# A change to a kernel

A Trainium2 kernel in Tile. Each change is traced through the code before it is run; then its result is given, and at the end why.

## The inputs

From the reference program:

~~~python
D_MODEL = 1024
BATCH = 1
SEQ = 2048
DEPTH = 1
D_MIX = D_MODEL
CONV_CH = D_MIX // 2
CONV_WIDTH = 31
FOX_HEADS = 8
FOX_HEAD_DIM = 64
FOX_WIDTH = FOX_HEADS * FOX_HEAD_DIM
Q_BLOCK = 128
N_MEM = 256
MEM_HEADS = 4
MEM_HEAD_DIM = 128
MEM_INNER = MEM_HEADS * MEM_HEAD_DIM
D_FF = 4 * D_MODEL
EPS = 1e-6
NEG_INF = -1e30
IN_COLS = 2 * CONV_CH + 3 * FOX_WIDTH + FOX_HEADS
kernel_name = "hymba_conformer_fox_sandwich_memory"
_drawn_inputs = setup_inputs
def setup_inputs(seed: int = 0) -> dict:
    key = jax.random.key(seed)
    ks = jax.random.split(key, 24)
    nrm = lambda k, shape, fan_in: jax.random.normal(k, shape, jnp.float32) * (fan_in ** -0.5)
    gain = lambda k, shape: 1.0 + 0.05 * jax.random.normal(k, shape, jnp.float32)
    small = lambda k, shape: 0.02 * jax.random.normal(k, shape, jnp.float32)
    L = DEPTH
    return {
        "x": jax.random.normal(ks[0], (BATCH, SEQ, D_MODEL), jnp.float32),
        "mem": jax.random.normal(ks[1], (BATCH, N_MEM, D_MODEL), jnp.float32),
        "norm_mix_pre": gain(ks[2], (L, D_MODEL)),
        "norm_mix_post": gain(ks[3], (L, D_MODEL)),
        "w_in": nrm(ks[4], (L, D_MODEL, IN_COLS), D_MODEL),
        "b_forget": jax.random.uniform(ks[5], (L, FOX_HEADS), jnp.float32, 1.0, 5.0),
        "conv_w": nrm(ks[6], (L, CONV_WIDTH, CONV_CH), CONV_WIDTH),
        "conv_b": small(ks[7], (L, CONV_CH)),
        "conv_ln_g": gain(ks[8], (L, CONV_CH)),
        "conv_ln_b": small(ks[9], (L, CONV_CH)),
        "w_out": nrm(ks[10], (L, D_MIX, D_MODEL), D_MIX),
        "norm_mem_pre": gain(ks[11], (L, D_MODEL)),
        "norm_mem_post": gain(ks[12], (L, D_MODEL)),
        "norm_memkv": gain(ks[13], (L, D_MODEL)),
        "w_mq": nrm(ks[14], (L, D_MODEL, MEM_INNER), D_MODEL),
        "w_mk": nrm(ks[15], (L, D_MODEL, MEM_INNER), D_MODEL),
        "w_mv": nrm(ks[16], (L, D_MODEL, MEM_INNER), D_MODEL),
        "w_mo": nrm(ks[17], (L, MEM_INNER, D_MODEL), MEM_INNER),
        "norm_mlp_pre": gain(ks[18], (L, D_MODEL)),
        "norm_mlp_post": gain(ks[19], (L, D_MODEL)),
        "w_up": nrm(ks[20], (L, D_MODEL, D_FF), D_MODEL),
        "w_down": nrm(ks[21], (L, D_FF, D_MODEL), D_FF),
    }
def setup_inputs(seed=0):
    import zlib
    import numpy as np
    out = dict(_drawn_inputs(seed))
    spreads = {}
    factors = {'conv_ln_b': 4.148}
    for name, (base, spread) in spreads.items():
        noise = np.random.default_rng([zlib.crc32(name.encode()), seed]).standard_normal(out[name].shape)
        drawn = base * np.exp(spread * noise) if base else spread * noise
        out[name] = __import__('jax').numpy.asarray(drawn.astype(out[name].dtype))
    for name, factor in factors.items():
        out[name] = (out[name] * factor).astype(out[name].dtype)
    return out
~~~

## The kernel

This version passes the check below. Parts that the changes do not touch are left out, as marked.

~~~python
from contextlib import ExitStack, contextmanager
import numpy as np
import concourse.bass as bass
import concourse.tile as tile
from concourse import mybir
from concourse._compat import with_exitstack
from concourse.masks import make_identity
F32 = mybir.dt.float32
F32R = mybir.dt.float32r
AF = mybir.ActivationFunctionType
ALU = mybir.AluOpType
AX = mybir.AxisListType
PSUM = bass.MemoryType.PSUM
DRAM = bass.MemoryType.DRAM
P = 128
S = 2048
D = 1024
KT = D // P
TC = 512
NCH = S // TC
HALF = 1024
NH = 8
DH = 64
CONV = 31
PAD = CONV - 1
CCH = 512
NMEM = 256
MH = 4
DFF = 4096
EPS = 1e-6
NEG = -1e30
# ... lines 32 to 46 stand in the diff
    pinned = False
    def __init__(self, tc, engine):
        self.tc, self.engine = tc, engine
    def __getattr__(self, name):
        op = getattr(self.engine, name)
        def issue(*args, **kw):
            ins = op(*args, **kw)
# ... lines 54 to 57 left out
class Trunk:
    def __init__(self, ctx, tc, ins, out):
# ... lines 60 to 67 left out
        self.sb = pool("sb")
        self.pp = pool("ps", space=PSUM)
        self.dr = pool("dr", space=DRAM)
    def _t(self, pool, shape, dt, tag, bufs, name):
        self.n += 1
        return pool.tile(shape, dt, name=f"{name}_{self.n}", tag=tag, bufs=bufs)
    def tile(self, tag, shape, dt=F32, name="t"):
        return self._t(self.sb, shape, dt, tag, BUFS[tag], name)
    def ps(self, tag, shape=(P, TC)):
        return self._t(self.pp, list(shape), F32, tag, BUFS[tag], tag)
    def st(self, shape, dt=F32, name="st"):
        return self._t(self.sb, shape, dt, "st", 12, name)
    def dram(self, shape, dt=F32, name="d"):
        self.n += 1
        return self.dr.tile(shape, dt, name=f"{name}_{self.n}", tag=f"{name}_{self.n}")
# ... lines 83 to 88 left out
    def load(self, dst, src):
        self.nc.gpsimd.dma_start(dst, src)
    def store(self, dst, src):
        self.nc.sync.dma_start(dst, src)
    def add(self, out, a, b):
        self.v.tensor_tensor(out=out, in0=a, in1=b, op=ALU.add)
    def mul(self, out, a, b):
        self.v.tensor_tensor(out=out, in0=a, in1=b, op=ALU.mult)
    def split(self, hi, lo, x):
        self.a.copy(hi, x)
        self.v.tensor_tensor(out=lo, in0=x, in1=hi.bitcast(F32), op=ALU.subtract)
    def scaled_split(self, hi, lo, x, s):
        self.a.activation(hi, x, AF.Copy, scale=s)
        self.v.scalar_tensor_tensor(
            out=lo, in0=x, scalar=s, in1=hi.bitcast(F32), op0=ALU.mult, op1=ALU.subtract)
    def weight(self, src, shape, into=None, g=MAIN):
        with self.ahead(SCHED["hw"]):
            raw = self.tile("wr", [P] + shape, F32, "wr")
            self.nc.sync.dma_start(raw, src)
            if into is None:
# ... lines 109 to 111 left out
            self.split(hi, lo, raw)
        return hi, lo
    def wtiles(self, src, g=MAIN):
        wh, wl = self.weight(src, [KT, P], g=g)
        return [(wh[:, k], wl[:, k]) for k in range(KT)]
    def mm3(self, ps, lhs, rhs, first=True, last=True):
        mm = self.nc.tensor.matmul
        n = len(lhs)
        for j, ((ah, al), (bh, bl)) in enumerate(zip(lhs, rhs)):
# ... lines 121 to 123 left out
    def square_sum(self, ss, x, first, tag):
# ... lines 125 to 129 left out
        self.add(ss, ss, sq)
    def token_mean(self, ss, mean):
        n = ss.shape[1] // P
        ps = self.ps("stat")
# ... lines 134 to 136 left out
    def token_rstd(self, ss, mean):
        n = ss.shape[1] // P
        r = self.st([P, 4], name="rstd")[:, :n]
        self.a.activation(r, self.token_mean(ss, mean), AF.Sqrt, bias=self.eps, scale=1.0)
        self.v.reciprocal(r, r)
        return r
    def spread(self, r):
        n = r.shape[1]
        ps = self.ps("stat")
        for t in range(n):
            self.nc.tensor.matmul(ps[:, t * P : (t + 1) * P], r[:, t : t + 1].to_broadcast([P, P]), self.ident,
# ... lines 148 to 150 left out
    def ktiles(hl):
        his, los = hl
        return [(his[k // 4][:, k % 4], los[k // 4][:, k % 4]) for k in range(KT)]
    def pair8(self, w, name, tags):
        ts = [self.tile(tag, [P, 4, w], F32R, name) for tag in tags]
        return ts[0::2], ts[1::2]
# ... lines 157 to 164 stand in the diff
        self.v.memset(self.mean_d, 1.0 / D)
        self.v.memset(self.mean_c, 1.0 / CCH)
        self.eps = ct([P, 1], "eps")
        self.v.memset(self.eps, EPS)
        self.a.activation(self.st([P, 1], name="warm"), self.eps, AF.Sqrt)
        self.g = ct([P, 7, KT], "gains")
        self.cw = ct([P, 4, CONV], "convw")
        self.cvec = ct([P, 3, 4], "cvec")
# ... lines 173 to 183 stand in the diff
        self.d_k = [[self.dram([2, 2, DH, HALF], name="dk") for _ in range(2)] for _ in range(4)]
        self.d_q = [[self.dram([2, 2, DH + 2, TC], name="dq") for _ in range(NCH)] for _ in range(4)]
# ... lines 186 to 191 stand in the diff
        self.d_x1 = [self.dram([P, KT, TC], name="dx1") for _ in range(NCH)]
        self.d_x2 = [self.dram([P, KT, TC], name="dx2") for _ in range(NCH)]
    def setup_late(self):
        nc, i = self.nc, self.i
        self.load(self.cw, i["conv_w"])
        self.load(self.cvec, i["cvec"])
        self.load(self.bf, i["b_forget"])
        z = self.tile("vs", [P, PAD], name="zpad")
        self.v.memset(z, 0.0)
        for t in range(4):
            self.store(self.d_u[t][:, :PAD], z)
        one = self.tile("mu", [NH, 2 * TC], name="one")
        self.v.memset(one, 1.0)
        for h in range(2):
            self.load(self.d_kx[h][:, 2], one[:, :HALF])
        for t in range(4):
            for c in range(NCH):
                self.load(self.d_q[t][c][:, :, DH:].rearrange("e l o t -> (e l) o t"),
                          one[:4].rearrange("p (o t) -> p o t", o=2))
        self.v.memset(self.wf.bitcast(F32), 0.0)
        raw = self.tile("vs", [P, KT, NH], name="wfraw")
        self.load(raw, i["w_f"])
        yield 1
        self.a.copy(self.wf[:, :, 0:NH], raw)
        self.v.tensor_tensor(out=self.wf[:, :, 32 : 32 + NH], in0=raw,
                                in1=self.wf[:, :, 0:NH].bitcast(F32), op=ALU.subtract)
    def mem_load(self):
        m = self.tile("bk", [P, KT, NMEM], name="mem")
        self.load(m, self.i["mem"].rearrange("k p t -> p k t"))
        return m[:, :4], m[:, 4:]
    def x_load(self, c, dma, tag, parts=2):
        xs = [self.tile(tag, [P, 4, TC], name="x") for _ in range(2)]
        n = KT // parts
        for k in range(0, KT, n):
            dma(xs[k // 4][:, k % 4 : k % 4 + n],
                self.i["x"][k : k + n, :, c * TC : (c + 1) * TC].rearrange("k p t -> p k t"))
        return xs
    def normed(self, xs, g, w, stag, out=None, tags=None):
        ss = self.tile(stag, [P, w], name="nss")
        for k in range(KT):
            self.square_sum(ss, xs[k // 4][:, k % 4], k == 0, stag)
# ... lines 233 to 237 left out
        sp = self.halves(out, xs, w, tags) if tags else iter(())
        for k in range(KT):
            x = xs[k // 4][:, k % 4]
# ... lines 241 to 246 left out
        for _ in sp:
            pass
    def halves(self, out, xs, w, tags):
        hl = self.pair8(w, "h", tags)
        out.extend(self.ktiles(hl))
        for k in range(0, KT, 2):
            sl = slice(k % 4, k % 4 + 2)
            self.split(hl[0][k // 4][:, sl], hl[1][k // 4][:, sl], xs[k // 4][:, sl])
            yield 1.2
    def memory(self):
# ... lines 257 to 260 left out
        mk = self.tile("bk", [P, MH, 2, NMEM], F32R, name="mk")
        for h in range(MH):
            w = self.wtiles(i["w_mk"][h], SIDE)
            ps = self.ps("pt")
# ... lines 265 to 268 left out
        mv = self.tile("bk", [P, 2, 2, MH * P], F32R, name="mv")
        pss = [self.ps("sc") for _ in range(2)]
        for q in range(4):
            wh, wl = self.weight(i["w_mv"][q], [2, MH * P], g=SIDE)
            for t in range(2):
                sl = slice(t * P, (t + 1) * P)
# ... lines 275 to 281 left out
    def mix_in(self, h, ht, late, after):
# ... lines 283 to 298 left out
        for b in range(2):
            wv = []
            for q in range(2):
                wv.append([self.tile("mu", [P, 4, 256], F32R, name="wv") for _ in range(2)])
                self.weight(i["w_v"][b, q], [4, 256], wv[q])
            wk = [(wv[k // 4][0][:, k % 4], wv[k // 4][1][:, k % 4]) for k in range(KT)]
            for t in range(8):
                sl = slice((t % 4) * P, (t % 4 + 1) * P)
                ps = self.ps("mm")
                self.mm3(ps[:, :256], [(a[:, sl], bb[:, sl]) for a, bb in ht[t // 4]], wk)
                v = self.tile("ms", [P, 4, 2, DH], F32R, name="v")
                pv = ps[:, :256].rearrange("p (h d) -> p h d", d=DH)
# ... lines 311 to 325 left out
            ps = self.ps("mm")
            self.mm3(ps, wg, ht[j])
            sig = self.tile("ms", [P, TC], name="sig")
            self.a.activation(sig, ps, AF.Sigmoid)
            yield 5.2
            ps = self.ps("mm")
# ... lines 332 to 342 left out
            ps = self.ps("mm")
            self.mm3(ps, w, ht[j])
            yield 5.1
            o = self.tile("mu", [P, 2, TC], F32R, name="qk")
# ... lines 347 to 371 left out
    def conv_norm(self, a, tag):
# ... lines 373 to 377 left out
        mu = self.ps("stat")
        self.nc.tensor.matmul(mu, self.ones[:, 0:1].to_broadcast([P, P]), tot, start=True, stop=True)
        ss = self.tile(tag, [P, TC], name="lss")
        for t in range(4):
            self.v.scalar_tensor_tensor(out=a[:, t], in0=mu, scalar=-1.0 / CCH, in1=a[:, t],
                                        op0=ALU.mult, op1=ALU.add)
# ... lines 384 to 388 left out
        for t in range(4):
            self.mul(a[:, t], a[:, t], r)
            self.a.activation(a[:, t], a[:, t], AF.Silu, bias=self.cvec[:, 2, t : t + 1],
                              scale=self.cvec[:, 1, t : t + 1])
            yield SCHED["y4"]
    def gate(self, h, ht):
        nc = self.nc
        W = HALF
        z, e, u, ln = [self.tile("mu", [NH, W], name="gate") for _ in range(4)]
        for j in range(2):
            ps = self.ps("mm")
            for k in range(KT):
                xh, xl = ht[j][k]
                nc.tensor.matmul(ps[: 32 + NH], self.wf[:, k], xh, start=k == 0, stop=False)
                nc.tensor.matmul(ps[: 32 + NH], self.wf[:, k], xl, start=False, stop=k == KT - 1)
            sl = slice(j * TC, (j + 1) * TC)
            self.a.copy(e[:, sl], ps[32 : 32 + NH])
            self.v.scalar_tensor_tensor(
                out=z[:, sl], in0=ps[:NH], scalar=self.bf, in1=e[:, sl], op0=ALU.add, op1=ALU.add)
            yield 3.5
        self.a.activation(e, z, AF.Abs)
        self.a.activation(e, e, AF.Exp, scale=-1.0)
        self.v.tensor_scalar(out=u, in0=e, scalar1=1.0, scalar2=None, op0=ALU.add)
        self.v.scalar_tensor_tensor(out=e, in0=u, scalar=-1.0, in1=e, op0=ALU.add, op1=ALU.subtract)
        self.a.activation(ln, u, AF.Ln)
        self.v.reciprocal(u, u)
        self.mul(e, e, u)
        self.v.tensor_tensor(out=ln, in0=ln, in1=e, op=ALU.subtract)
        self.v.tensor_scalar(out=z, in0=z, scalar1=0.0, scalar2=None, op0=ALU.min)
        self.v.tensor_tensor(out=ln, in0=ln, in1=z, op=ALU.subtract)
        self.v.tensor_tensor_scan(
            out=u, data0=self.ones[:NH, 0:1].to_broadcast([NH, W]), data1=ln,
            initial=0.0 if h == 0 else self.carry, op0=ALU.mult, op1=ALU.add)
        if h == 0:
            self.a.copy(self.carry, u[:, W - 1 : W])
        self.split(e.bitcast(F32R), z.bitcast(F32R), u)
        self.store(self.d_kx[h][:, 0], e)
        self.store(self.d_kx[h][:, 1], z)
    def attend(self, c):
        nc = self.nc
        peaks, sums = [], []
        for hd in range(NH):
            T = {}
# ... lines 432 to 457 stand in the diff
            yield g, w, slice(g * HALF, g * HALF + w)
    def peaks(self, c, hd, T):
        nc = self.nc
        t, e = hd // 2, hd % 2
        L = TC * (c + 1)
        T["kb"] = kb = self.tile("bk", [P, L], F32R, name="kb")
        for g, w, sl in self.halves_of(L):
            self.load(kb[:DH, sl], self.d_k[t][g][e, 0, :, :w])
            self.load(kb[DH : DH + 3, sl], self.d_kx[g][hd, :, :w])
        q1 = self.tile("bq", [P, TC], F32R, name="q1")
        self.load(q1[: DH + 2], self.d_q[t][c][e, 0])
        mx = self.st([P, 4, 4], name="mx")
        for t4 in range(4):
            Lt = c * TC + (t4 + 1) * P
            for n, k0 in enumerate(range(0, Lt, TC)):
                w = min(TC, Lt - k0)
                ps = self.ps("sc")
                nc.tensor.matmul(ps[:, :w], q1[: DH + 2, t4 * P : (t4 + 1) * P], kb[: DH + 2, k0 : k0 + w],
                                 start=True, stop=True)
                if k0 + w == Lt:
                    self.v.tensor_tensor_reduce(
                        out=ps[:, :w], in0=ps[:, :w], in1=self.mask[:, TC - w :], op0=ALU.add, op1=ALU.max,
                        scale=1.0, scalar=-3e38, accum_out=mx[:, t4, n : n + 1])
                else:
                    self.v.tensor_reduce(mx[:, t4, n : n + 1], ps, axis=AX.X, op=ALU.max)
                yield 0.23 * w / TC
            if t4 == 1:
                T["ka"] = ka = self.tile("bk", [P, L], F32R, name="ka")
                T["v"] = v = self.tile("bk", [P, L // P, P], F32R, name="vv")
                T["q"] = q = self.tile("bu", [P, 2, TC], F32R, name="q")
                for g, w, sl in self.halves_of(L):
                    self.load(ka[:, sl], self.d_k[t][g][e, :, :, :w].rearrange("l d t -> (l d) t"))
                    self.load(v[:, 8 * g : 8 * g + w // P], self.d_v[g][hd, :, : w // P])
                for r in range(2):
                    self.load(q[r * DH : (r + 1) * DH, 0], self.d_q[t][c][e, 0, :DH])
                self.load(q[: DH + 2, 1], self.d_q[t][c][e, 1])
        nm = self.st([P, 4], name="nm")
        self.v.tensor_reduce(nm, mx[:, :, : c + 1], axis=AX.X, op=ALU.max, negate=True)
        ps = self.ps("stat")
        nc.tensor.transpose(ps[:4, :P], nm, self.ident)
        mr = self.tile("row", [4, P], F32R, name="mr")
        self.a.copy(mr, ps[:4, :P])
        self.store(self.d_m[c][hd], mr.bitcast(F32))
        self.load(T["q"][DH + 2 : DH + 3, 1], self.d_m[c][hd].rearrange("a b -> (a b)")[None])
    def values(self, c, hd, T):
        nc = self.nc
        e = hd % 2
# ... lines 505 to 550 stand in the diff
    def residual(self, ys, ss, xs, dst):
        r = self.token_rstd(ss, self.mean_d)
        yield 1.5
        r = self.spread(r)
        yield 1
        for k in range(KT):
            y = ys[k // 2][:, k % 2]
            self.mul(y, y, r)
            self.add(y, y, xs[k // 4][:, k % 4])
# ... lines 560 to 577 stand in the diff
                          self.d_rs[c].rearrange("(t e) n -> e t n", e=2)[e : e + 1, 2 * b : 2 * b + 2]
                          .to_broadcast([DH, 2, TC]))
        yield 1
# ... lines 581 to 593 stand in the diff
            ps = self.ps(g["ps"])
            self.mm3(ps, w, kt)
            self.take_y(ps, ys, f, self.g[:, 1], ss, g["s"])
            yield 5.2
        xs = self.x_load(c, self.load, g["k"])
        yield from self.residual(ys, ss, xs, self.d_x1[c])
        h2 = self.pair8(TC, "h2", [g["k"]] * 4)
        s2 = self.tile(g["s"], [P, TC], name="s2s")
        for k in range(KT):
            x = ys[k // 2][:, k % 2]
            self.scaled_split(h2[0][k // 4][:, k % 4], h2[1][k // 4][:, k % 4], x, self.g[:, 2, k : k + 1])
            self.square_sum(s2, x, k == 0, g["s"])
            yield SCHED["y2"]
        sc = self.token_rstd(s2, self.mean_d)
        self.v.tensor_scalar(out=sc, in0=sc, scalar1=float(P) ** -0.5, scalar2=None, op0=ALU.mult)
        yield from self.cross(c, h2, sc, g)
# ... lines 610 to 622 stand in the diff
            self.split(*q2[f], ps)
            yield 5.2
        mk = self.tile(g["k"], [P, MH, 2, NMEM], F32R, name="mk2")
        self.load(mk, self.d_mk)
        mv = self.tile(g["k"], [P, 2, 2, MH * P], F32R, name="mv2")
        self.load(mv, self.d_mv)
        o2 = [self.tile(g["k"], [P, 2, 2, TC], F32R, name="mo") for _ in range(2)]
        os = []
        pend = None
        for hd in range(MH + 1):
            if hd < MH:
                qh, ql = q2[hd]
                p = self.tile(g["u"], [P, 4, NMEM], name="mp")
                rsum = self.st([P, 4], name="rsum")
                for a in range(2):
                    ps = self.ps(g["ps"])
                    for b in range(2):
                        qsl = slice((2 * a + b) * P, (2 * a + b + 1) * P)
                        self.mm3(ps[:, b * NMEM : (b + 1) * NMEM], [(qh[:, qsl], ql[:, qsl])],
                                 [(mk[:, hd, 0], mk[:, hd, 1])])
                    mx = self.st([P, 2], name="mmx")
                    self.v.tensor_reduce(mx, ps.rearrange("p (b m) -> p b m", b=2), axis=AX.X, op=ALU.max)
                    self.v.scalar_tensor_tensor(out=mx, in0=mx, scalar=-1.0, in1=sc[:, 2 * a : 2 * a + 2],
                                                   op0=ALU.mult, op1=ALU.mult)
                    for b in range(2):
                        t = 2 * a + b
                        self.a.activation(p[:, t], ps[:, b * NMEM : (b + 1) * NMEM], AF.Exp,
                                             bias=mx[:, b : b + 1], scale=sc[:, t : t + 1],
                                             accum_out=rsum[:, t : t + 1])
                    yield 0.7
                self.v.reciprocal(rsum, rsum)
# ... lines 654 to 657 left out
            if pend is not None:
                pp, ph = pend
                pts = []
                for m in range(2):
                    ps = self.ps(g["tp"])
                    for t in range(4):
                        nc.tensor.transpose(ps[:, t * P : (t + 1) * P], pp[:, t, m * P : (m + 1) * P], self.ident)
                    pt = self.tile(g["u2"], [P, 2, TC], F32R, name="mpt")
                    self.split(pt[:, 0], pt[:, 1], ps)
                    pts.append((pt[:, 0], pt[:, 1]))
                    yield 0.6
                ps = self.ps(g["pv"])
                dsl = slice(ph * P, (ph + 1) * P)
                self.mm3(ps, [(mv[:, m, 0, dsl], mv[:, m, 1, dsl]) for m in range(2)], pts)
                o = o2[ph // 2][:, ph % 2]
                self.split(o[:, 0], o[:, 1], ps)
                os.append((o[:, 0], o[:, 1]))
# ... lines 675 to 681 stand in the diff
            self.load(xs[b], self.d_x1[c][:, 4 * b : 4 * b + 4])
        for f2 in range(4):
            wh, wl = self.weight(i["w_mo"][f2], [2, MH, P], g=g)
            for e in range(2):
                f = 2 * f2 + e
                ps = self.ps(g["ps"])
                self.mm3(ps, [(wh[:, e, k], wl[:, e, k]) for k in range(MH)], os)
                self.take_y(ps, ys, f, self.g[:, 4], ss, g["s"])
                yield 2.6
        yield from self.residual(ys, ss, xs, self.d_x2[c])
        self.x2[c] = ys
    def mlp_prep(self, c):
        nc = self.nc
        xs = self.x2[c]
        hl = self.pair8(TC, "h3", ["mk"] * 4)
        ss = self.tile("ms", [P, TC], name="ss3")
        for k in range(KT):
            x = xs[k // 2][:, k % 2]
            self.scaled_split(hl[0][k // 4][:, k % 4], hl[1][k // 4][:, k % 4], x, self.g[:, 5, k : k + 1])
            self.square_sum(ss, x, k == 0, "ms")
            yield 1.3
        r4 = self.tile("row", [P, 4], name="r2")
        self.v.tensor_scalar(out=r4, in0=self.token_mean(ss, self.mean_d), scalar1=EPS, scalar2=None, op0=ALU.add)
        self.v.reciprocal(r4, r4)
        self.h3[c] = (self.ktiles(hl), r4)
        self.kept = self.x2.pop(c)
    def mlp(self, c, before=(), ahead=()):
        nc, i = self.nc, self.i
        before, ahead = iter(before), iter(ahead)
        ht, r4 = self.h3.pop(c)
        ys = [self.tile("mk", [P, 4, TC], name="yacc") for _ in range(2)]
        ssy = r2 = None
        def up(f):
            hid = self.tile("mu", [P, 2, TC], F32R, name="hid")
            w = self.wtiles(i["w_up"][f])
            ps = self.ps("mm")
            self.mm3(ps, w, ht)
            r = self.tile("ms", [P, TC], name="relu")
            self.a.activation(r, ps, AF.Relu)
            self.a.activation(r, r, AF.Square)
            self.split(hid[:, 0], hid[:, 1], r)
# ... lines 723 to 725 left out
        for f in range(5):
            hids.append(up(f))
            next(before, None)
            next(before, None)
            yield 5.2
        for _ in before:
            pass
        for blk in range(nb):
            cur, hids = hids[:4], hids[4:]
            if blk == nb - 1 and c == NCH - 1:
                yield from self.finale(c, cur, ys, r4)
                return
            if blk == nb - 1:
                r2 = self.tile("ms", [P, TC], name="r2b")
                self.a.copy(r2, self.spread(r4))
                ssy = self.tile("ms", [P, TC], name="ssy")
            for o2 in range(4):
                wh, wl = self.weight(i["w_down"][blk, o2], [2, 4, P])
                for e in range(2):
                    o = 2 * o2 + e
                    ps = self.ps("mm")
                    self.mm3(ps, [(wh[:, e, k], wl[:, e, k]) for k in range(4)], cur)
                    y = ys[o // 4][:, o % 4]
                    if blk == 0:
                        self.a.copy(y, ps)
                    else:
                        self.add(y, ps, y)
                    if blk == nb - 1:
                        self.mul(y, y, r2)
                        self.square_sum(ssy, y, o == 0, "ms")
                if blk == nb - 1:
                    for _ in range(3):
                        next(ahead, None)
                yield 5.2
            for f in range(4 * blk + 5, min(4 * blk + 9, DFF // P)):
                hids.append(up(f))
                yield 5.2
        for _ in ahead:
            pass
        self.fin[c] = (ys, ssy)
    def finale(self, c, cur, ys, r4):
        ws = []
        for o2 in range(4):
            w = self.tile("bk", [P, 2, 2, 4, P], F32R, name="wlast")
            ws.append(self.weight(self.i["w_down"][DFF // 512 - 1, o2], [2, 4, P], (w[:, 0], w[:, 1])))
        r2 = self.tile("ms", [P, TC], name="r2b")
        self.a.copy(r2, self.spread(r4))
        def out(sl, ssy):
            r = self.spread(self.token_rstd(ssy, self.mean_d))
            yield
            for f in range(KT):
                y = ys[f // 4][:, f % 4, sl]
                self.v.scalar_tensor_tensor(out=y, in0=y, scalar=self.g[:, 6, f : f + 1], in1=r,
                                            op0=ALU.mult, op1=ALU.mult)
                self.add(y, y, self.kept[f // 2][:, f % 2, sl])
                if f % 2:
                    dst = self.out[f - 1 : f + 1, :, c * TC + sl.start : c * TC + sl.stop]
                    self.store(dst.rearrange("k p t -> p k t"), ys[f // 4][:, f % 4 - 1 : f % 4 + 1, sl])
                yield
        prior = iter(())
        for b in range(TC // QB):
            sl = slice(b * QB, (b + 1) * QB)
            ssy = self.tile("ms", [P, QB], name="ssy")
            for o in range(KT):
                wh, wl = ws[o // 2]
                ps = self.ps("mm")[:, :QB]
                self.mm3(ps, [(wh[:, o % 2, k], wl[:, o % 2, k]) for k in range(4)],
                         [(h[:, sl], l[:, sl]) for h, l in cur])
                y = ys[o // 4][:, o % 4, sl]
                self.add(y, ps, y)
                self.mul(y, y, r2[:, sl])
                self.square_sum(ssy, y, o == 0, "ms")
                next(prior, None)
                yield 2.6
            for _ in prior:
                pass
            prior = out(sl, ssy)
        for _ in prior:
            pass
    def mlp_out(self, c):
        nc = self.nc
        ys, ssy = self.fin.pop(c)
        r = self.spread(self.token_rstd(ssy, self.mean_d))
        yield 1
        xs = []
        def fetch(f):
            xs.append(self.tile("ms", [P, TC], name="x2r"))
            self.load(xs[f], self.d_x2[c][:, f])
        fetch(0)
        for f in range(KT):
            if f + 1 < KT:
                fetch(f + 1)
            y = ys[f // 4][:, f % 4]
            self.v.scalar_tensor_tensor(out=y, in0=y, scalar=self.g[:, 6, f : f + 1], in1=r,
                                           op0=ALU.mult, op1=ALU.mult)
            self.add(y, y, xs[f])
            if f % 2:
                self.store(self.out[f - 1 : f + 1, :, c * TC : (c + 1) * TC].rearrange("k p t -> p k t"),
                           ys[f // 4][:, f % 4 - 1 : f % 4 + 1])
            yield 1
    def conv_flush(self, c):
        while self.bg and self.bg[0][0] <= c:
            with self.ahead(-SCHED["hb"]):
                self.bg.pop(0)[2]()
    def background(self, t):
        while self.bg and self.tb < t:
            _, cost, fn = self.bg.pop(0)
            self.tb += cost
            with self.ahead(-SCHED["hb"]):
                fn()
    def steps(self, gen, ahead):
        gen = iter(gen)
        while True:
            p = self.tc.cur_priority
            self.tc.cur_priority = p - int(ahead)
            c = next(gen, 0)
# ... lines 842 to 845 left out
    def drive(self, main, side=(), ratio=1.0, bg=0.0, drain=True):
# ... lines 847 to 850 left out
        for c in main:
            tm += c
            while ts < tm * ratio:
                s = next(side, 0)
                if s is None:
# ... lines 856 to 860 left out
        for s in side if drain else ():
            if s is None:
                break
            ts += s
            self.background((tm + ts) * bg)
    def run(self):
        nc = self.nc
        self.bg = []
        self.setup()
        self.h3, self.x2, self.fin = {}, {}, {}
        xs = self.x_load(0, nc.sync.dma_start, "mk", 4)
        nc.sync.dma_start(self.g, self.i["gains"])
        h = [[] for _ in range(NCH)]
        tags = ["mk"] * 4, ["mk", "mk", "bk", "bk"]
        n0 = self.normed(xs, self.g[:, 0], TC, "ms", h[0], tags[0])
        xs = [xs] + [None] * 3
        def norm(c, *to):
            xs[c] = self.x_load(c, nc.sync.dma_start if c == 1 else self.load, "bk")
            yield 1
            yield from self.normed(xs[c], self.g[:, 0], TC, "ms" if c == 1 else "bs", *to)
        def side():
            yield from self.memory()
            yield from norm(2)
            yield from norm(3)
        def halves(c):
            yield from self.halves(h[c], xs[c], TC, tags[c % 2])
        Engine.pinned = True
        late = self.setup_late()
        next(late)
        next(n0)
        n1 = norm(1, h[1], tags[1])
        m0 = self.mix_in(0, h[:2], n1, halves(2))
        next(m0)
        next(n0)
        next(n0)
        next(n0)
        next(m0)
        next(n1)
        self.drive(n0)
        self.drive(late)
        next(n1)
        for _ in range(4):
            next(m0)
        Engine.pinned = False
        self.drive(m0, side(), ratio=SCHED["r0"], bg=SCHED["a0"])
        done = set()
        def tail():
            for c in range(NCH):
                yield from self.attend(c)
# ... lines 910 to 916 stand in the diff
            while c not in done:
                next(side, None)
            yield from self.mlp_prep(c)
        m1 = self.mix_in(1, h[2:], halves(3), prep(0))
        self.drive(m1, side, ratio=SCHED["a1"], bg=SCHED["b1"], drain=False)
        self.drive(self.mlp(0, (), prep(1)), side, ratio=SCHED["m0"], bg=SCHED["bm"], drain=False)
# ... lines 923 to 926 left out
def trunk_kernel(ctx: ExitStack, tc: tile.TileContext, *args):
    ins = dict(zip(_NAMES, args))
# ... lines 929 to 931 left out
def _layout(a):
# ... lines 933 to 938 left out
    L = {}
    L["x"] = f["x"].T.reshape(KT, P, S)
    L["mem"] = f["mem"].T.reshape(KT, P, NMEM)
    L["gains"] = np.stack([vec(f[n]) for n in (
        "norm_mix_pre", "norm_mix_post", "norm_mem_pre", "norm_memkv", "norm_mem_post",
        "norm_mlp_pre", "norm_mlp_post")], axis=1)
# ... lines 945 to 947 left out
    L["w_f"] = w[:, 2560:].reshape(KT, P, NH).transpose(1, 0, 2)
    L["b_forget"] = f["b_forget"].reshape(NH, 1)
    L["conv_w"] = f["conv_w"].reshape(CONV, 4, P).transpose(2, 1, 0)
    L["cvec"] = np.stack([vec(f[n]) for n in ("conv_b", "conv_ln_g", "conv_ln_b")], axis=1)
# ... lines 952 to 959 left out
def kernel(**inputs):
    import concourse.bacc as bacc
    from concourse.bass_utils import run_bass_kernel_spmd
    nc = bacc.Bacc("TRN2", target_bir_lowering=False, num_devices=1)
    arrays, args = {}, []
    for name, a in _layout(inputs).items():
        arrays[f"in_{name}_dram"] = a
        args.append(nc.dram_tensor(f"in_{name}_dram", a.shape, mybir.dt.from_np(a.dtype), kind="ExternalInput").ap())
    args.append(nc.dram_tensor("out_0_dram", (KT, P, S), F32, kind="ExternalOutput").ap())
# ... lines 969 to 973 left out
~~~

## The check

Each version is built for the chip and then run in the instruction-level simulator with its race detector on. The run must end, and the outputs must be finite and agree with the reference within bounds. A version can fail by a data race, a semaphore race, a deadlock, NaN or inf, wrong values, a read of memory that it has not written, or a refusal by the build. The simulator fills memory that was never written with NaN and refuses most reads of bytes that still belong to an earlier tile. Tile gives a tile its slot at its first write; tiles of one tag take their slots in the order in which the code first writes them, while other ready work may be reordered; a deadlock over slots is found when the kernel is built.

## Change 1, to the kernel above

~~~diff
--- before.py
+++ after.py
@@ -32,15 +32,14 @@
 QB = 256
 BUFS = {
     "wr": 2, "wh": 2, "wl": 2, "xh": 1, "xl": 1,
-    "mk": 6, "bk": 7,
-    "mu": 5, "bu": 2, "bp": 2,
+    "mk": 6, "bk": 6,
+    "mu": 5, "bu": 2, "bp": 4,
     "ms": 4, "bs": 3, "bq": 2, "ba": 2, "vs": 3,
     "row": 2,
     "mm": 2, "sc": 2, "pt": 2, "o": 1, "stat": 1,
 }
 MAIN = dict(k="mk", u="mu", u2="mu", s="ms", ps="mm", tp="mm", pv="mm", w=("wh", "wl"))
-SIDE = dict(k="bk", u="bu", u2="bp", s="bs", ps="sc", tp="pt", pv="o", w=("xh", "xl"))
-FIRST = dict(SIDE, rb="bu", y1="bp", q1=("bq", "ba"))
+SIDE = dict(k="bk", u="bp", u2="bp", s="bs", ps="sc", tp="pt", pv="o", w=("xh", "xl"))
 SCHED = dict(hw=135, hb=117, hs=62.8, hm=39.2, r0=0.243, a0=0.35, a1=1.16, b1=0.186, m0=0.85, m1=0.986, m2=1.12,
            bm=0.161, y1=3.05, y2=2.3, y3=2.97, y4=1.95)
 class Engine:
@@ -157,8 +156,11 @@
     def setup(self):
         nc, i = self.nc, self.i
         ct = lambda shape, name, dt=F32: self.cpool.tile(shape, dt, name=name)
-        self.ident = ct([P, P], "ident")
-        make_identity(nc, self.ident)
+        self.identr = ct([P, P], "identr", F32R)
+        self.ident = self.identr.bitcast(F32)
+        tmp = self.tile("ba", [P, P], name="itmp")
+        make_identity(nc, tmp)
+        self.a.copy(self.identr, tmp)
         self.ones = ct([P, 1], "ones")
         self.v.memset(self.ones, 1.0)
         self.mean_d, self.mean_c = ct([P, 1], "mean_d"), ct([P, 1], "mean_c")
@@ -173,11 +175,18 @@
         self.bf = ct([NH, 1], "bf")
         self.wf = ct([P, KT, 32 + NH], "wf", F32R)
         self.carry = ct([NH, 1], "carry")
+        self.onesr = ct([P, P], "onesr", F32R)
+        self.v.memset(self.onesr.bitcast(F32), 1.0)
         self.mask = ct([P, TC], "mask")
         nc.gpsimd.memset(self.mask, 0.0)
         nc.gpsimd.affine_select(out=self.mask[:, TC - P :], in_=self.mask[:, TC - P :], pattern=[[-1, P]],
                                 compare_op=ALU.is_ge, fill=NEG, base=0, channel_multiplier=1)
-        self.rs = {c: ct([P, NH, 4], f"rs{c}") for c in range(NCH)}
+        self.maskr = ct([P, P], "maskr", F32R)
+        tmp = self.tile("ba", [P, P], name="mtmp")
+        nc.gpsimd.memset(tmp, 0.0)
+        nc.gpsimd.affine_select(out=tmp, in_=tmp, pattern=[[1, P]], compare_op=ALU.is_ge, fill=NEG, base=0,
+                                channel_multiplier=-1)
+        self.a.copy(self.maskr, tmp)
         self.d_u = [self.dram([P, PAD + S], name="du") for _ in range(4)]
         self.d_cu = [self.dram([P, 4, TC], name="dcu") for _ in range(NCH)]
         self.d_att = [self.dram([4, P, TC], name="datt") for _ in range(NCH)]
@@ -186,6 +195,7 @@
         self.d_kx = [self.dram([NH, 3, HALF], name="dkx") for _ in range(2)]
         self.d_m = [[self.dram([4, P], name="dm") for _ in range(NH)] for _ in range(NCH)]
         self.d_v = [self.dram([NH, P, 8, P], name="dv") for _ in range(2)]
+        self.d_sum = [self.dram([NH, TC], name="dsum") for _ in range(NCH)]
         self.d_rs = [self.dram([NH, TC], name="drs") for _ in range(NCH)]
         self.d_mk = self.dram([P, MH, 2, NMEM], name="dmk")
         self.d_mv = self.dram([P, 2, 2, MH * P], name="dmv")
@@ -432,26 +442,20 @@
             peaks.append(self.peaks(c, hd, T))
             sums.append(self.values(c, hd, T))
         n = 4 * (c + 1)
-        def chain(gens):
-            for g in gens:
-                yield from g
-        p1, p2 = chain(peaks), chain(sums)
-        for _ in range(n + 4):
-            cost = next(p1, None)
-            if cost is not None:
+        yield from peaks[0]
+        for hd in range(NH):
+            nxt = peaks[hd + 1] if hd + 1 < NH else iter(())
+            for step, cost in enumerate(sums[hd]):
                 yield cost
-        for cost in p2:
-            yield cost
-            cost = next(p1, None)
-            if cost is not None:
-                yield cost
-        flat = self.rs[c].rearrange("p a b -> p (a b)")
-        self.v.reciprocal(flat, flat)
-        ps = self.ps("stat")
-        nc.tensor.transpose(ps[:32, :P], flat, self.ident)
-        rt = self.tile("bs", [32, P], name="rt")
-        self.a.copy(rt, ps[:32, :P])
-        self.store(self.d_rs[c].rearrange("a (b c) -> (a b) c", c=P), rt)
+                for _ in range(2 if step >= n // 4 else 0):
+                    cost = next(nxt, None)
+                    if cost is not None:
+                        yield cost
+            yield from nxt
+        rt = self.tile("bs", [P, NH * 4], name="rt")
+        self.load(rt, self.d_sum[c].rearrange("a (b c) -> (a b) c", c=NH * 4))
+        self.v.reciprocal(rt, rt)
+        self.store(self.d_rs[c].rearrange("a (b c) -> (a b) c", c=NH * 4), rt)
     def halves_of(self, L):
         for g in range((L + HALF - 1) // HALF):
             w = min(HALF, L - g * HALF)
@@ -505,46 +509,50 @@
         ka, kb, v, q = T["ka"], T["kb"], T["v"], T["q"]
         nk = 4 * (c + 1)
         o = self.ps("o")
-        acc = None
-        prev = None
-        for j in range(nk + 1):
-            cur = None
-            if j < nk:
-                q0 = max(j - 4 * c, 0) * P
-                js = slice(j * P, (j + 1) * P)
-                ps = self.ps("pt")
-                nc.tensor.matmul(ps[:, q0:], ka[:, js], q[:, 0, q0:], start=True, stop=False)
-                nc.tensor.matmul(ps[:, q0:], kb[: DH + 3, js], q[: DH + 3, 1, q0:], start=False, stop=True)
-                p = self.tile("ba" if j == 0 else "bs", [P, TC], name="p")
-                self.a.activation(p[:, q0:], ps[:, q0:], AF.Exp)
-                if j >= 4 * c:
-                    dg = p[:, q0 : q0 + P]
-                    nc.gpsimd.affine_select(out=dg, in_=dg, pattern=[[1, P]], compare_op=ALU.is_ge, fill=0.0,
-                                            base=0, channel_multiplier=-1)
-                pp = self.tile("bp", [P, 2, TC], F32R, name="pp")
-                self.split(pp[:, 0, q0:], pp[:, 1, q0:], p[:, q0:])
-                if j == 0:
-                    acc = p
-                else:
-                    nc.gpsimd.tensor_tensor(out=acc[:, q0:], in0=acc[:, q0:], in1=p[:, q0:], op=ALU.add)
-                cur = (j, q0, pp)
-            if prev is not None:
-                k, z, pp = prev
-                for l in range(2):
-                    nc.tensor.matmul(o[:, z:], v[:, k], pp[:, l, z:], start=k == 0 and l == 0,
-                                     stop=k == nk - 1 and l == 1)
-            prev = cur
-            if j < nk:
-                yield 0.9 * (TC - q0) / TC
-        ps = self.ps("stat")
-        for t in range(4):
-            nc.tensor.matmul(ps[:, t : t + 1], acc[:, t * P : (t + 1) * P], self.ones, start=True, stop=True)
-        self.a.copy(self.rs[c][:, hd], ps[:, :4])
+        acc = self.tile("ba", [P, TC], name="acc")
+        queue = []
+        def product():
+            k, z, pp = queue.pop(0)
+            for l in range(2):
+                nc.tensor.matmul(o[:, z:], v[:, k], pp[:, l, z:], start=k == 0 and l == 0,
+                                 stop=k == nk - 1 and l == 1)
+        for j in range(nk):
+            q0 = max(j - 4 * c, 0) * P
+            js = slice(j * P, (j + 1) * P)
+            diag = j >= 4 * c
+            ps = self.ps("pt")
+            nc.tensor.matmul(ps[:, q0:], ka[:, js], q[:, 0, q0:], start=True, stop=False)
+            nc.tensor.matmul(ps[:, q0:], kb[: DH + 3, js], q[: DH + 3, 1, q0:], start=False, stop=not diag)
+            if diag:
+                nc.tensor.matmul(ps[:, q0 : q0 + P], self.identr, self.maskr, start=False, stop=True)
+            pp = self.tile("bp", [P, 2, TC], F32R, name="pp")
+            self.a.activation(pp[:, 0, q0:], ps[:, q0:], AF.Exp)
+            self.a.activation(ps[:, q0:], ps[:, q0:], AF.Exp)
+            self.v.tensor_tensor(out=pp[:, 1, q0:], in0=ps[:, q0:], in1=pp[:, 0, q0:].bitcast(F32),
+                                 op=ALU.subtract)
+            if j == 0:
+                self.v.tensor_copy(acc, ps)
+            else:
+                self.add(acc[:, q0:], ps[:, q0:], acc[:, q0:])
+            queue.append((j, q0, pp))
+            if len(queue) > 2:
+                product()
+            yield 0.9 * (TC - q0) / TC
+        while queue:
+            product()
+        sp = self.tile("bp", [P, 2, TC], F32R, name="sp")
+        self.split(sp[:, 0], sp[:, 1], acc)
         tmp = self.tile("bs", [P, TC], name="otmp")
         mine, other = slice(e * DH, (e + 1) * DH), slice((1 - e) * DH, (2 - e) * DH)
         self.a.copy(tmp[mine], o[other])
         self.add(tmp[mine], o[mine], tmp[mine])
         self.store(self.d_att[c][hd // 2, mine], tmp[mine])
+        ps = self.ps("stat")
+        for l in range(2):
+            nc.tensor.matmul(ps, self.onesr, sp[:, l], start=l == 0, stop=l == 1)
+        row = self.tile("bs", [1, TC], name="srow")
+        self.a.copy(row, ps[:1])
+        self.store(self.d_sum[c][hd : hd + 1], row)
     def take_y(self, ps, ys, f, g, ss, tag):
         self.a.activation(ys[f // 2][:, f % 2], ps, AF.Copy, scale=g[:, f : f + 1])
         self.square_sum(ss, ps, f == 0, tag)
@@ -560,18 +568,16 @@
             if k % 2:
                 self.store(dst[:, k - 1 : k + 1], ys[k // 2])
             yield SCHED["y1"]
-    def pairs(self, g, role, name):
-        if role in g and role != "k":
-            return [self.tile(g[role], [P, 2, TC], name=name) for _ in range(2)]
-        y = self.tile(g["k"], [P, 4, TC], name=name)
-        return [y[:, 0:2], y[:, 2:4]]
+    def pairs(self, tag, n, name, dt=F32):
+        return [self.tile(tag, [P, 2, TC], dt, name=name) for _ in range(n)]
     def mix_out(self, c, g):
         nc, i = self.nc, self.i
         cu = self.tile(g["k"], [P, 4, TC], name="cu")
         self.load(cu, self.d_cu[c])
-        at = self.tile(g["k"], [P, 4, TC], name="at")
-        self.load(at, self.d_att[c].rearrange("t p n -> p t n"))
-        rb = self.pairs(g, "rb", "rb")
+        at = self.pairs("bp", 2, "at")
+        for b in range(2):
+            self.load(at[b], self.d_att[c][2 * b : 2 * b + 2].rearrange("t p n -> p t n"))
+        rb = self.pairs("bu", 2, "rb")
         for e in range(2):
             for b in range(2):
                 self.load(rb[b][e * DH : (e + 1) * DH],
@@ -581,13 +587,14 @@
         yield from self.conv_norm(cu, g["s"])
         hl = self.pair8(TC, "cat", [g["k"]] * 4)
         for b in range(2):
-            if b == 1:
-                for k in range(2):
-                    self.mul(at[:, 2 * k : 2 * k + 2], at[:, 2 * k : 2 * k + 2], rb[k])
-            self.split(hl[0][b], hl[1][b], (cu, at)[b])
+            for k in range(2):
+                sl = slice(2 * k, 2 * k + 2)
+                if b == 1:
+                    self.mul(at[k], at[k], rb[k])
+                self.split(hl[0][b][:, sl], hl[1][b][:, sl], at[k] if b else cu[:, sl])
             yield SCHED["y3"]
         kt = self.ktiles(hl)
-        ys = self.pairs(g, "k", "y") + self.pairs(g, "y1", "y")
+        ys = self.pairs("bp", 4, "y")
         ss = self.tile(g["s"], [P, TC], name="ss")
         for f in range(KT):
             w = self.wtiles(i["w_out"][f], g)
@@ -610,13 +617,9 @@
     def cross(self, c, h2, sc, g):
         nc, i = self.nc, self.i
         kt = self.ktiles(h2)
-        q2 = []
+        q2 = [[q[:, 0], q[:, 1]] for q in self.pairs("bu", 2, "mq", F32R)]
+        q2 += [[self.tile(t, [P, TC], F32R, name="mq") for t in ("bq", "ba")] for _ in range(2)]
         for f in range(MH):
-            if f == 2 and "q1" in g:
-                q2 += [[self.tile(t, [P, TC], F32R, name="mq") for t in g["q1"]] for _ in range(2)]
-            elif f % 2 == 0:
-                mq = self.tile(g["k"], [P, 2, 2, TC], F32R, name="mq")
-                q2 += [[mq[:, h, 0], mq[:, h, 1]] for h in range(2)]
             w = self.wtiles(i["w_mq"][f], g)
             ps = self.ps(g["ps"])
             self.mm3(ps, w, kt)
@@ -675,7 +678,7 @@
                 yield 1.5
             if hd < MH:
                 pend = (p, hd)
-        ys = self.pairs(g, "k", "y2") + self.pairs(g, "y1", "y2")
+        ys = self.pairs("bp", 4, "y2")
         ss = self.tile(g["s"], [P, TC], name="ss2")
         xs = [self.tile(g["k"], [P, 4, TC], name="x1") for _ in range(2)]
         for b in range(2):
@@ -910,7 +913,7 @@
                 while self.x2:
                     yield None
                 self.conv_flush(c)
-                yield from self.mix_out(c, FIRST if c == 0 else SIDE)
+                yield from self.mix_out(c, SIDE)
                 done.add(c)
         side = tail()
         def prep(c):
~~~

### Trace

1. Hunks, in order.
 - BUFS: bk 7→6, bp 2→4. SIDE's `u` moves bu→bp and FIRST is removed.
 - setup: `identr` (F32R) with `ident` as its bitcast, `onesr`, `maskr`, two "ba" temporaries; `rs` is removed and `d_sum` added.
 - attend: one peaks generator ahead of one values generator; sums travel through `d_sum`.
 - values: mask by matmul, exp twice, `acc` in "ba", a queue of pp in "bp", `sp` in "bp", a sum matmul into "stat".
 - pairs/mix_out: `at` 2 bp, `rb` 2 bu, `ys` 4 bp.
 - cross: q2 in bu, bq, ba; y2 in 4 bp.
 - tail: always SIDE.

2. Space. bk loses 8 KiB and bp gains 2×4 KiB, so they cancel. Constants: identr replaces ident (512 B), onesr and maskr add 1024 B, rs frees 4×128 = 512 B. Net growth is 512 B. The visible tags give 194 KiB plus about 7.3 KiB of small tiles. The large "vs" tiles are in left-out lines, so the total cannot be formed.

3. Are the new operands legal? `onesr` is memset through `.bitcast(F32)`, as `wf` is. identr and maskr are written by `self.a.copy` into F32R tiles. The tensor_tensor forms with `ps[:, q0:]` have one PSUM input each and an SBUF second input. ScalarE writes `ps` in fp32, a 4-byte dtype. gpsimd touches only the SBUF `tmp`. All are legal.

4. Is the mask the right way round? maskr keeps 0 where column − partition >= 0 and puts NEG elsewhere: rows are keys, columns queries, the same predicate as the removed affine_select. `identr.T @ maskr` adds it at `ps[:, q0 : q0 + P]` with start=False, over bits set by the two earlier matmuls. Exp of about −1e30 is 0. For c=0, j=3, q0=384, the block is 384:512. Correct. The matmul with the stop flag writes only the block, but on the chip `last_mm` behaves as 0x0 according to the Trainium skill's PSUM page.

5. Accumulator: j=0 has q0=0 for every c, so `tensor_copy(acc, ps)` writes all 512 columns from a full tile. Later trips add on q0:. pp[:, :, :q0] is never read, because product uses `z`. Sound.

6. Queue: at j=2 three pp are live and product pops one. The last three trips leave two for `while queue`. start falls on k=0, l=0 and stop on k=nk−1, l=1. Each pp needs one of four slots, and `sp` comes after the drain. Within a head this fits.

7. Sums: `ps = onesr.T @ sp` gives every row the column sum; row 0 goes to d_sum[hd]. Reload splits 512 as (b c), c=32, so (a b) = 8×16 = 128 rows of 32. The store to d_rs uses the same map. Shapes agree, and Tile orders the DRAM tile.

8. bk at 6: heads hd and hd+1 take 3+3, and peaks[hd+2] starts only after sums[hd] is exhausted. mix_out: cu + 4 cat = 5; 4 cat + 2 x = 6; 2 x + 4 h2 = 6; 4 h2 + mk + mv = 6; then o2 after h2. It fits.

9. bp in cross: p(hd), p(hd−1) and two mpt make 4. The older mpt are released by the preceding mm3. It fits. y2 then takes all 4 bp slots.

10. How long does y2 hold them? `self.x2[c] = ys`; the next reader is mlp_prep(c), through `scaled_split` and `self.square_sum(ss, x, ...)`. But tail goes straight on into attend(c+1) and stops at `while self.x2: yield None` only after it. So values of attend(c+1) may be coded before mlp_prep(c), with every bp slot held by x2[c]. Previously SIDE kept x2 in two of seven bk slots, leaving five bk and all bp slots.

11. Does that alone deadlock? Not necessarily: later work may be scheduled first, so mlp_prep(c) could run and release bp. For c=0, x2[0] waits during mix_in(1), whose end is mlp_prep(0); no printed main-side stat tile precedes it there, and the old FIRST also filled both bp slots. That case closes unless a left-out line matters.

12. c=1: prep(1) is `ahead` of mlp(0) and is advanced only in the last block. Before it the code does `self.a.copy(r2, self.spread(r4))`: a "stat" tile (bufs 1) and then an "ms" tile. mlp_prep(1)'s `ss3` is an "ms" tile coded after r2, so it must be first written after r2.

13. Is values(2, 0) coded before that spread? mlp(0): 32 ups and 32 downs at 5.2 make 333; the last block starts at 312. With ratio 0.85 the side has had about 265. attend(1) costs 8×(5.85+1.5) = 59. mix_out(1) costs about 1+7.8+6+42+27+18+21+16+21+27 = 187, plus left-out yields. That is about 249 if the left-out yields add only about 3, leaving about 16 for attend(2): peaks[0] 2.4, values[0] 9.5, interleaved peaks[1] 2.4, i.e. 14.3. Any head start from mix_in(1) at ratio 1.16 adds to it. So head 0's `ps = self.ps("stat")` for the sums is probably coded before the r2 spread, though some of drive is left out.

14. The resulting cycle:
 - head 0's pp waits for a bp slot held by x2[1];
 - x2[1] is released only after square_sum in mlp_prep(1), which writes ss3 in "ms";
 - ss3 comes after r2 in "ms" order;
 - r2 needs the spread's stat tile;
 - that stat tile comes after head 0's sum tile in "stat" order, which needs sp, which needs pp.
 No reordering between tags opens it. In the old code pp had bp slots free for c=1, so the stat tile was written and the chain was open.

15. Remaining places: `kept` for c=3 stays in bp through finale, which uses bk, ms, mm and stat; no attend follows. bq/ba for q2 take 2 each, free once q1 and acc are done.

16. Weighing: arithmetic, mask and sum layout hold. The one fault met is the slot cycle through bp, ms and stat at chunk 1, found when the kernel is built. It rests on the side generator being far enough ahead, which the printed costs favour by a moderate margin. The forecast is a deadlock.

Verdict before the run: it deadlocks (chance of passing: 36 in 100).

### Result

The version deadlocked.

~~~text
DeadlockException: Deadlock detected!
Tile q_1888_10702 (needed by I-10707, InstDMACopy from kernel.py::89) is waiting for a slot of tag 'bu' of pool 'sb' (bufs=2); all of that tag's slots are held by q_1774_10186, q_1821_10388.
Tile acc_1898_10745 (needed by I-10746, InstTensorScalarPtr from kernel.py::52) is waiting for a slot of tag 'vs' of pool 'sb' (bufs=3); all of that tag's slots are held by acc_1695_9703, cu_1694_9701, cu_1897_10743.
Tile kb_1865_10604 (needed by I-10605, InstDMACopy from kernel.py::89) is waiting for a slot of tag 'bk' of pool 'sb' (bufs=6); all of that tag's slots are held by ka_1772_10184, ka_1819_10386, kb_1763_10158, kb_1799_10294, vv_1773_10185, vv_1820_10387.
Tile pt_1795_10274 (needed by I-10275, InstMatmult from kernel.py::524) is waiting for a slot of tag 'pt' of pool 'ps' (bufs=2); all of that tag's slots are held by pt_1791_10258, pt_1793_10266.
Tile pp_1792_10261 (needed by I-10262, InstActivation from kernel.py::52) is waiting for a slot of tag 'bp' of pool 'sb' (bufs=4); all of that tag's slots are held by y2_1662_9533, y2_1663_9534, y2_1664_9535, y2_1665_9536.
Tile q1_2014_11261 (needed by I-11262, InstDMACopy from kernel.py::89) is waiting for a slot of tag 'bq' of pool 'sb' (bufs=2); all of that tag's slots are held by q1_1866_10609, q1_1937_10932.
Tile mm_2137_11799 (needed by I-11800, InstMatmult from kernel.py::120) is waiting for a slot of tag 'mm' of pool 'ps' (bufs=2); all of that tag's slots are held by mm_2082_11547, mm_2110_11674.
Tile wh_2198_12076 (needed by I-12078, InstTensorCopy from kernel.py::52) is waiting for a slot of tag 'wh' of pool 'sb' (bufs=2); all of that tag's slots are held by wh_2135_11795, wh_2171_11952.
Tile wr_2256_12340 (needed by I-12341, InstDMACopy from kernel.py::106) is waiting for a slot of tag 'wr' of pool 'sb' (bufs=2); all of that tag's slots are held by wr_2197_12074, wr_2227_12217.
[cut]
~~~

## Trying a fix

Steps 10 and 14 found it: `pp_1792` waits for "bp", whose four slots are `y2_1662` to `y2_1665`, the second residual kept in `self.x2`. The repair must leave "bp" to attend; "bk", previously its home, has room.

~~~diff
--- before.py
+++ after.py
@@ -679,5 +679,6 @@
             if hd < MH:
                 pend = (p, hd)
-        ys = self.pairs("bp", 4, "y2")
+        y = [self.tile(g["k"], [P, 4, TC], name="y2") for _ in range(2)]
+        ys = [y[b][:, s : s + 2] for b in range(2) for s in (0, 2)]
         ss = self.tile(g["s"], [P, TC], name="ss2")
         xs = [self.tile(g["k"], [P, 4, TC], name="x1") for _ in range(2)]
~~~

All four "bp" slots return to attend. The kept residual leaves it four "bk" slots: three for one head and `kb` for the next, whose peaks need no `ka`, so the "stat" order stays open. In cross, two o2, two x1 and two y2 make six; in finale, two kept and four wlast make six. Space is unchanged. The risks are faults hidden behind the deadlock and "bk" use in left-out lines; passing is likelier than not. Chance of passing: 72 in 100.

The patched version deadlocked.

~~~text
DeadlockException: Deadlock detected!
Tile acc_911_5513 (needed by I-5514, InstTensorScalarPtr from kernel.py::52) is waiting for a slot of tag 'vs' of pool 'sb' (bufs=3); all of that tag's slots are held by acc_785_4673, cu_784_4671, cu_910_5511.
Tile q_1011_6039 (needed by I-6042, InstDMACopy from kernel.py::89) is waiting for a slot of tag 'bu' of pool 'sb' (bufs=2); all of that tag's slots are held by q_929_5665, q_968_5833.
Tile q1_997_5970 (needed by I-5971, InstDMACopy from kernel.py::89) is waiting for a slot of tag 'bq' of pool 'sb' (bufs=2); all of that tag's slots are held by q1_921_5648, q1_954_5764.
Tile y2_847_5040 (needed by I-5066, InstActivation from kernel.py::52) is waiting for a slot of tag 'bk' of pool 'sb' (bufs=6); all of that tag's slots are held by h_509_2928, h_510_2929, mo_797_4724, mo_798_4725, x1_850_5043, x1_851_5044.
[cut]
~~~

### A second try, on top of the first

The first patch fell short: it also moved chunk 0, which did not have the fault. The message, cut after four waits, has `y2_847` waiting for "bk", held by `h_509`, `h_510`, `mo_797`, `mo_798`, `x1_850` and `x1_851`. The two h tiles are half of h[3], from `tags[1]`. `mix_in(1)` still reads them, likely behind `prep(0)`, whose place in it is left out, and `prep(0)` needs `x2[0]`. So chunk 0 has four slots: four cat, four h2, mk, mv and two mo, or two mo and two x1 fit; y2 does not. The failing version got past chunk 0 with y2 in "bp" and stopped on chunk 1's `y2_1662` to `y2_1665`. The repair keeps "bp" for chunk 0 and uses "bk" from chunk 1 on, when h[3] is finished.

~~~diff
--- before.py
+++ after.py
@@ -679,6 +679,9 @@
             if hd < MH:
                 pend = (p, hd)
-        y = [self.tile(g["k"], [P, 4, TC], name="y2") for _ in range(2)]
-        ys = [y[b][:, s : s + 2] for b in range(2) for s in (0, 2)]
+        if c == 0:
+            ys = self.pairs("bp", 4, "y2")
+        else:
+            y = [self.tile(g["k"], [P, 4, TC], name="y2") for _ in range(2)]
+            ys = [y[b][:, s : s + 2] for b in range(2) for s in (0, 2)]
         ss = self.tile(g["s"], [P, TC], name="ss2")
         xs = [self.tile(g["k"], [P, 4, TC], name="x1") for _ in range(2)]
~~~

Chunk 0 returns to the placement that the first build got past. From chunk 1 on no h tile holds "bk": two mo, two x1 and two y2 fill six, then attend has four "bk" slots and all of "bp", and its "stat" tiles no longer wait for `mlp_prep`. Space is unchanged. The finale uses exactly six. Left are an order in left-out lines and a value or space fault that the deadlock hid; a pass is likely. Chance of passing: 82 in 100.

The patched version passed the check.

The run confirms the split by chunk in the simulator; the patched version was not run on a chip. It cures the deadlock, but gives up y2 in "bp" after chunk 0. While such a residual is held, only `kb` of the next head has a "bk" slot beside the three tiles of the current head. Chunk 0 still fills "bp". The first try's "previously its home" is true only after chunk 0, which used one "bk" and two "bp" tiles. `prep(0)`'s place was guessed.

## Why change 1 failed

The deciding rule comes from the check's text and the message: tiles of one tag take their slots in code order, and the next one waits while all of that tag's slots are held. Before the change, chunk 1's residual took two of seven `bk` slots and none of `bp`, so `pp` could always be written. The `ms` and `stat` links of step 14 stay likely, since that part of the message is cut.

The first patch met a second fault under the same rule. A slot total has to include tiles that the other generator still holds. In chunk 0 the main side's normed input keeps two `bk` slots, likely until after `prep(0)`, so side work has four of six. Before the change chunk 0 needed at most five of seven, because `FIRST` put half of the residual in `bp`, `rb` in `bu` and half of the queries in `bq` and `ba`. In the change all of it is in `bp`, `at` too, and the queries are in `bu`, `bq` and `ba`, so the need is four. From chunk 1 on, the readers of those two tiles in `mix_in(1)` do not wait for the residual `x2[c]`, so all six slots can serve the side work.

On a chip. The build stops while the instructions are being ordered, so no program exists and nothing reaches a chip.

The trace in hindsight. The forecast was right, and steps 10, 13 and 14 point at the chunk that failed: `x2[1]` against `attend(2)`. The ids of the first message confirm that chunk.

Step 13's printed costs give 59 + 187 = 246. Its "about 249" allows about 3 for yields in left-out lines. At most 19 of the 265 are left, less what those yields really cost, so 14.3 fits only if they are small or the head start from `mix_in(1)` makes up for them. That head 0's sum tile was coded before the `r2b` spread remains likely.

Step 8 counts six `bk` slots for `mix_out` and `cross` without the two that the main side can still hold during chunk 0. The change's own placement needs no more than four at once there, but the first patch relied on six. Step 11's "whose end is mlp_prep(0)" is not supported: where `mix_in` advances `prep(0)` stands in left-out lines. The space doubt of step 2 is settled by the patched version, which adds no tag, size or slot count and passed.

To carry over. When a change moves long-lived results onto a tag that a later producer also uses, count the slots left while they are held, chunk by chunk and including those that the other generator still holds. Then follow the releasing reader's own tiles through every single-slot or ordered tag it shares with that producer.
